# A change to a kernel

A Trainium2 kernel in raw Bass. Each change is traced through the code before it is run; then its result is given, and at the end why.

## The inputs

From the reference program:

~~~python
D_MODEL = 1024
BATCH = 1
SEQ = 256
DEPTH = 2
DEC_BATCH = 8
DEC_SEQ = 4
PAST_LEN = 1024
PAGE_SIZE = 128
HEAD_DIM = 64
A_HEADS = 6
A_BRANCHES = ((128, 1), (512, 4), (2048, 16))
A_MAX_WINDOW = 2048
B_HEADS = 10
B_KV_HEADS = 2
B_BLOCK = 256
B_TOPK = 3
Q_CHUNK = 128
C_WIDTH = 512
C_GROUP = 16
C_GROUPS = C_WIDTH // C_GROUP
C_STATE = 64
D_HEADS = 8
D_Q_LORA = 256
D_KV_LORA = 128
D_NOPE = 64
D_ROPE = 32
D_VDIM = 64
ROPE_THETA = 10000.0
P_HEADS = 8
P_NKEYS = 128
P_EXPERTS = P_NKEYS * P_NKEYS
P_DKEY = 256
P_TOPK = 16
P_CHUNK = 256
EPS = 1e-6
N_EVEN = (DEPTH + 1) // 2
N_ODD = DEPTH // 2
EVEN_IN = 3 * A_HEADS * HEAD_DIM + B_HEADS * HEAD_DIM + 2 * B_KV_HEADS * HEAD_DIM
EVEN_OUT = (A_HEADS + B_HEADS) * HEAD_DIM
ODD_IN = C_WIDTH + D_Q_LORA + D_KV_LORA + D_ROPE
ODD_OUT = C_WIDTH + D_HEADS * D_VDIM
kernel_name = 'hybrid_dilated_moba_s5_mla_peer_step'
F32 = jnp.float32
~~~

The reference program's inputs, by name, type and shape:

~~~text
x_prompt: float32 [1, 256, 1024]
x_sample: float32 [8, 4, 1024]
cache_a_k: float32 [1, 8, 1024, 6, 64]
cache_a_v: float32 [1, 8, 1024, 6, 64]
cache_b_k: float32 [1, 80, 128, 2, 64]
cache_b_v: float32 [1, 80, 128, 2, 64]
state_c_re: float32 [1, 8, 32, 64]
state_c_im: float32 [1, 8, 32, 64]
cache_d_ckv: float32 [1, 80, 128, 128]
cache_d_kpe: float32 [1, 80, 128, 32]
page_table: int32 [8, 8]
g_mix: float32 [2, 1024]
g_ffn: float32 [2, 1024]
ev_w_in: float32 [1, 1024, 2048]
ev_w_out: float32 [1, 1024, 1024]
ev_g_qa: float32 [1, 64]
ev_g_ka: float32 [1, 64]
ev_g_qb: float32 [1, 64]
ev_g_kb: float32 [1, 64]
od_w_in: float32 [1, 1024, 928]
od_w_out: float32 [1, 1024, 1024]
s5_a_re: float32 [1, 32, 64]
s5_a_im: float32 [1, 32, 64]
s5_log_dt: float32 [1, 32]
s5_b_re: float32 [1, 32, 64, 16]
s5_b_im: float32 [1, 32, 64, 16]
s5_c_re: float32 [1, 32, 16, 64]
s5_c_im: float32 [1, 32, 16, 64]
s5_d: float32 [1, 512]
s5_w_glu: float32 [1, 512, 512]
s5_b_glu: float32 [1, 512]
mla_g_cq: float32 [1, 256]
mla_g_ckv: float32 [1, 128]
mla_w_uq: float32 [1, 256, 768]
mla_w_uk: float32 [1, 128, 512]
mla_w_uv: float32 [1, 128, 512]
mla_g_qn: float32 [1, 64]
mla_g_qr: float32 [1, 32]
mla_g_kn: float32 [1, 64]
mla_g_kr: float32 [1, 32]
peer_w_q: float32 [2, 1024, 2048]
peer_k1: float32 [2, 8, 128, 128]
peer_k2: float32 [2, 8, 128, 128]
peer_u: float32 [2, 16384, 1024]
peer_v: float32 [2, 16384, 1024]
~~~

## The kernel

This version passes the check below. Parts that the changes do not touch are left out, as marked.

~~~python
import math
import numpy as np
import concourse.bass as bass
from concourse import mybir
from contextlib import ExitStack
F32 = mybir.dt.float32
F32R = mybir.dt.float32r
BF16 = mybir.dt.bfloat16
U32 = mybir.dt.uint32
I32 = mybir.dt.int32
ALU = mybir.AluOpType
ACT = mybir.ActivationFunctionType
AX = mybir.AxisListType.X
ds = bass.ds
P = 128
D = 1024
KC = D // P
SEQ, DEC_B, DEC_T = 256, 8, 4
NS = DEC_B * DEC_T
NT = SEQ + NS
TILES = ((0, P, 0), (1, P, P), (2, NS, SEQ))
PAST, PAGE = 1024, 128
PAGES = PAST // PAGE
HD = 64
AH, BH, BKV = 6, 10, 2
GQ = BH // BKV
# ... lines 27 to 32 stand in the diff
NBLK = PAST // BLK
DH, DN, DR = 8, 64, 32
DQK = DN + DR
CQ, CKV = 256, 128
SCH, SG2 = 16, 8
PH, TOPK, NK = 8, 16, 128
ROWS = 32
POOL_ROWS = 60
# ... lines 41 to 49 left out
def hidden_column(t):
    return t if t >= SEQ else t // P * P + 4 * (t % 32) + t % P // 32
def group_tokens(g):
    kind, j = g
    return [SEQ + 4 * j + i for i in range(4)] if kind == "sample" else [P * kind + 32 * i + j for i in range(4)]
# ... lines 55 to 66 left out
SCALE_AB = 1.0 / math.sqrt(HD)
SCALE_D = 1.0 / math.sqrt(DQK)
class Carver:
    def __init__(self, regions, base, size):
        self.region, self.size, self.at = regions[base], size, 0
    def skip_to(self, at):
        self.at = at
        return self
    def take(self, *shape, parts=P, dt=F32):
        n = int(np.prod(shape)) // (2 if dt is BF16 else 1)
        assert self.at + n <= self.size, (self.at, n, self.size)
        v = self.region[0:parts, self.at:self.at + n]
        self.at += n
        if dt is not F32:
            v = v.bitcast(dt)
        if len(shape) == 2:
            v = v.rearrange("p (a b) -> p a b", b=shape[1])
        if len(shape) == 3:
            v = v.rearrange("p (a b c) -> p a b c", b=shape[1], c=shape[2])
        if len(shape) == 4:
            v = v.rearrange("p (a b c d) -> p a b c d", b=shape[1], c=shape[2], d=shape[3])
        return v
# ... lines 89 to 91 left out
def build(nc, I, O, stop=4):
    ctx = ExitStack()
    with ctx:
        sems = {}
        def sem(name):
            if name not in sems:
                sems[name] = ctx.enter_context(nc.semaphore(name))
            return sems[name]
# ... lines 100 to 103 left out
        arena = {at: ctx.enter_context(nc.sbuf_tensor(name, [P, n], F32))
                 for name, at, n in (("keep", 0, R1_0), ("region1", R1_0, R1_N), ("region2", R2_0, R2_N), ("ring", RING_0, RING_N))}
        def tile_at(name, shape, at, dt=F32, parts=P):
            return nc.alloc_sbuf_tensor_at(name, [parts] + shape, dt, offset=base + 4 * at)[(slice(None),) * (1 + len(shape))]
# ... lines 108 to 111 left out
        ident = keep.take(P)
        iota = keep.take(NK)
        before = keep.take(NBLK, NBLK)
# ... lines 115 to 118 left out
        pages = keep.take(PAGES * DEC_B, parts=1, dt=I32)
# ... lines 120 to 124 left out
        PTMP = Carver(arena, RING_0, RING_N).skip_to(7600).take(P)
        r1 = Carver(arena, R1_0, R1_N)
        W_IN0 = r1.take(KC, EVEN_IN)
        r1.skip_to(0)
        KA = r1.take(4, 3, AK)
        VA = r1.take(4, AKC, 3 * P)
        OT0 = r1.take(KC, NT)
        O0 = r1.take(2, D)
        r1.skip_to(17664)
        GAIN0 = r1.take(NORMED, HD)
        r1.skip_to(0)
# ... lines 136 to 142 stand in the diff
        PTP = r2.take(2, 4, P)
        r2s = r2.at
        RS24 = r2.take(NORMED)
        r3 = Carver(arena, RING_0, RING_N)
        HTOK = r3.take(3, D)
        norm0 = Carver(arena, R2_0, R2_N).skip_to(3 * EVEN_IN + NORMED * NT)
        HTOK0 = norm0.take(3, D)
        SQ = norm0.take(NORMED, HD)
        assert norm0.at <= r2s
        r3.skip_to(0)
        TBL0 = r3.take(8, 768)
        SP_ = r3.take(2, 512)
        PP_ = r3.take(2, 512)
        r3.skip_to(0)
# ... lines 157 to 161 left out
        QBA = r3.take(3, DEC_B, 32)
        QBB = r3.take(DEC_B, 64)
        KNA = r3.take(3, NS)
        KNB = r3.take(NS)
        OS_ = r3.take(3 * P)
        SUNITS = [("a", 0), ("b", 0), ("b", 1), ("a", 1), ("b", 2), ("b", 3)]
        r2 = Carver(arena, R2_0, R2_N).skip_to(r2s + NORMED)
        MX = r2.take(2, 2)
        SUMS = r2.take(4, 2)
        RSUM = r2.take(2)
        GATE = r2.take(NBLK)
        CMP = r2.take(NBLK, NBLK)
        CMP2 = r2.take(NBLK, NBLK)
        RANK = r2.take(NBLK)
        MX1 = r2.take(2)
        SUM1 = r2.take(2)
# ... lines 178 to 185 left out
        tops = Carver(arena, R2_0, R2_N).skip_to(HB[3] + 2 * PH * NT - R2_0)
# ... lines 187 to 220 left out
        class Row:
            def __init__(self, at, end):
                self.at, self.end = at, end
            def take(self, name, *shape, parts=P, dt=F32):
                v = tile_at(name, list(shape), self.at, dt, parts)
                self.at += (int(np.prod(shape)) + 7) // 8 * 8
                assert self.at <= self.end, (name, self.at, self.end)
                return v
# ... lines 229 to 240 left out
        after = Row(lat.at - 416 - 2 * NT + (PAGES + 1) * P, HB[0] + 8192)
# ... lines 242 to 330 left out
        d_full, d_free, a_full, a_free = (sem(n) for n in ("dve_bank_full", "dve_bank_free", "act_bank_full", "act_bank_free"))
# ... lines 332 to 538 left out
        def _(pe):
            nd, na = [0], [0]
            def to_dve():
                if nd[0] >= 4:
                    pe.wait_ge(d_free, nd[0] - 3)
                nd[0] += 1
                return DB[(nd[0] - 1) % 4]
# ... lines 546 to 554 left out
            def norm(k):
                for t, rows, _ in TILES:
                    pe.wait_ge(sem("h_tok_ready"), 3 * k + t + 1)
                    for c in range(2):
                        bank = to_dve()
                        for j in range(4):
                            src = HTOK[0:rows, t, (4 * c + j) * P:(4 * c + j + 1) * P]
                            ins = pe.transpose(bank[:, j * P:j * P + rows], src, ident[0:rows, 0:rows])
                        ins.then_inc(d_full, 1)
            def prompt_attention(units, name, q_of, k_of, v_of, probs, pt):
                def scores(u):
                    pair, qt = u
                    nk = P * (qt + 1)
                    bank = to_dve()
                    for hh in range(2):
                        h = 2 * pair + hh
                        ins = pe.matmul(bank[:, hh * nk:hh * nk + nk], q_of(h, qt), k_of(h, nk), start=True, stop=True)
                    ins.then_inc(d_full, 1)
                def fill(bank):
                    for _ in range(2):
                        pe.matmul(bank[:, 0:P], ident, ident, start=True, stop=True)
                def turn(n, u):
                    pair, qt = u
                    bank = to_act()
                    fill(bank)
                    pe.wait_ge(sem(name + "_probs"), n + 1)
                    for hh in range(2):
                        for kt in range(qt + 1):
                            ins = pe.transpose(bank[:, (hh * (qt + 1) + kt) * P:(hh * (qt + 1) + kt + 1) * P],
                                               probs[:, n % 2, (hh * (qt + 1) + kt) * P:(hh * (qt + 1) + kt + 1) * P], ident)
                    ins.then_inc(a_full, 1)
                def values(n, u):
                    pair, qt = u
                    bank = to_dve()
                    fill(bank)
                    pe.wait_ge(sem(name + "_pt"), n + 1)
                    for hh in range(2):
                        ins = mm(bank[:, hh * HD:hh * HD + HD],
                                 [(pt[:, n % 2, hh * (qt + 1) + kt, :], v_of(2 * pair + hh, kt)) for kt in range(qt + 1)])
                    ins.then_inc(d_full, 1)
# ... lines 595 to 601 left out
            def turn_tokens(src, t, rows, c0, c1, signal_ring):
                for c in range(c0, c1, 4):
                    bank = signal_ring()
                    for j in range(4):
                        ins = pe.transpose(bank[:, j * P:j * P + rows], src(c + j), ident[0:rows, 0:rows])
                    ins.then_inc(a_full if signal_ring is to_act else d_full, 1)
            def out_projection(l, OT):
# ... lines 609 to 613 left out
                def prompt_half(t, n):
                    bank = to_dve()
                    mm(bank[:, :], [(OT[:, c, t * P:t * P + P], columns(c, 512 * n, 512)) for c in range(KC)]).then_inc(d_full, 1)
                def turn(t):
                    rows = TILES[t][1]
                    pe.wait_ge(sem("h_tok_ready"), 3 * (2 * l + 1) + t + 1)
                    for c in range(2):
                        bank = to_dve()
                        for j in range(4):
                            src = HTOK[0:rows, t, (4 * c + j) * P:(4 * c + j + 1) * P]
                            ins = pe.transpose(bank[:, j * P:j * P + rows], src, ident[0:rows, 0:rows])
                        ins.then_inc(d_full, 1)
# ... lines 626 to 630 left out
                bank = to_dve()
                for c in range(KC):
                    for g in range(4):
                        ins = pe.matmul(bank[NS * g:NS * g + NS, 0:256], OT[:, c, SEQ:NT], columns(c, 256 * g, 256), start=(c == 0), stop=(c == KC - 1),
                                        skip_group_check=True)
                ins.then_inc(d_full, 1)
                turn(1)
                turn(2)
            def peer(l):
                pe.wait_ge(sem("h_ready"), 6 * (2 * l + 2))
                def quad_scores(c):
                    pe.wait_ge(sem(f"keys_loaded{c // 2}"), 16 * (l + 1))
                    pe.wait_ge(sem("peer_q_ready"), 16 * l + 4 * (c + 1))
                    for t in range(2):
                        bank = to_dve()
# ... lines 646 to 648 left out
                        ins.then_inc(d_full, 1)
# ... lines 650 to 661 left out
                ins.then_inc(d_full, 1)
                def turn_route(t):
                    pe.wait_ge(sem("route_tok_ready"), 3 * l + t + 1)
                    bank = to_dve()
                    for j in range(3):
                        if t < 2:
                            ins = pe.transpose(bank[:, j * P:j * P + P], ROUTE[:, t, j, :], ident)
                        else:
                            for c in range(4):
                                R = slice(NS * c, NS * c + NS)
                                ins = pe.matmul(bank[R, j * P:j * P + NS], ROUTE[R, t, j, 0:2 * TOPK], ident[R, R], start=True, stop=True)
                    ins.then_inc(d_full, 1)
# ... lines 674 to 780 left out
            for t in range(2):
                pe.wait_ge(sem(f"x_loaded{t}"), 16)
                for c in range(2):
                    bank = to_dve()
                    for j in range(4):
                        ins = pe.transpose(bank[:, j * P:j * P + P], X[:, t, (4 * c + j) * P:(4 * c + j + 1) * P], ident)
                    ins.then_inc(d_full, 1)
            for t in range(2):
# ... lines 789 to 793 left out
                if t == 0:
                    pe.wait_ge(sem("h_tok_ready"), 3)
                    for c in range(2):
                        bank = to_dve()
                        for j in range(4):
                            ins = pe.transpose(bank[:, j * P:j * P + NS], HTOK0[0:NS, 2, (4 * c + j) * P:(4 * c + j + 1) * P], ident[0:NS, 0:NS])
                        ins.then_inc(d_full, 1)
            pe.wait_ge(sem("h_ready"), 6)
            bank = to_act()
            for c in range(KC):
                for g in range(4):
                    ins = pe.matmul(bank[NS * g:NS * g + NS, :], HT[:, c, SEQ:NT], W_IN0[:, c, 512 * g:512 * g + 512], start=(c == 0), stop=(c == KC - 1),
# ... lines 806 to 827 stand in the diff
            prompt_attention(units0, "prompt0", q0, k0, v0, PP_, PTP)
            pe.wait_ge(sem("prompt0_done"), 16)
            for t in range(2):
                turn_tokens(lambda c: O0[:, t, c * P:c * P + P], t, P, 0, 8, to_act)
            def sample_scores(kind, r):
                if kind == "a":
                    pe.wait_ge(sem("ka_loaded"), 4 * 16 * (r + 1))
                    for lo, hi in ((0, 512), (512, AK)):
                        bank = to_dve()
                        for c in range(3):
                            for i in range(4):
                                ins = pe.matmul(bank[32 * i:32 * i + 32, 0:hi - lo], QBA[:, c, 4 * r + i, :], KA[:, i, c, lo:hi], start=(c == 0), stop=(c == 2),
                                                skip_group_check=True)
                        if hi == AK:
                            ins = mm(bank[:, AK - lo:AK - lo + NS],
                                     [(QBA[:, c, 4 * r:4 * r + 4, :].rearrange("p b e -> p (b e)"), KNA[:, c, :]) for c in range(3)])
                        ins.then_inc(d_full, 1)
                else:
                    for i in range(2):
                        pe.wait_ge(sem(f"kvb_loaded{2 * (r % 2) + i}"), 16 * PAGES * (r // 2 + 1))
                    for c in range(2):
                        bank = to_dve()
# ... lines 850 to 852 left out
                        ins.then_inc(d_full, 1)
                    bank = to_dve()
                    pe.matmul(bank[:, 0:NS], QBB[:, 2 * r:2 * r + 2, :].rearrange("p b e -> p (b e)"), KNB, start=True, stop=True).then_inc(d_full, 1)
            def sample_gate(r):
                pe.wait_ge(sem("gate_ready"), r + 1)
                bank = to_dve()
                pe.matmul(bank[:, 0:NBLK], group, GATE, start=True, stop=True).then_inc(d_full, 1)
            def sample_turn(n, kind):
                pe.wait_ge(sem("sample0_exp"), n + 1)
                chunks = AKC if kind == "a" else PAGES
                for c0 in range(0, chunks + 1, 4):
                    bank = to_act()
                    for c in range(c0, min(c0 + 4, chunks + 1)):
                        w = P if c < chunks else NS
                        ins = pe.transpose(bank[0:w, (c - c0) * P:(c - c0 + 1) * P], SS_[:, n % 2, c * P:c * P + w], ident)
                    ins.then_inc(a_full, 1)
            def sample_values(n, kind, r):
                pe.wait_ge(sem("sample0_pt"), n + 1)
                bank = to_dve()
                if kind == "a":
                    pe.wait_ge(sem("va_loaded"), 4 * 16 * (r + 1))
                    for k in range(AKC + 1):
                        for i in range(4):
                            rows = slice(32 * i, 32 * i + 32)
                            p, v = (PTS[:, k, rows], VA[:, i, k, :]) if k < AKC else (PTS[0:NS, k, rows], Z[0:NS, 2, VA0:QB0])
                            ins = pe.matmul(bank[rows, 0:3 * P], p, v, start=(k == 0), stop=(k == AKC), skip_group_check=True)
                else:
                    for k in range(PAGES + 1):
                        for i in range(2):
                            rows = slice(64 * i, 64 * i + 64)
                            p, v = (PTS[:, k, rows], KVS[2 * (r % 2) + i][:, k, P:2 * P]) if k < PAGES else (PTS[0:NS, k, rows], Z[0:NS, 2, VB0:EVEN_IN])
                            ins = pe.matmul(bank[rows, 0:P], p, v, start=(k == 0), stop=(k == PAGES), skip_group_check=True)
                ins.then_inc(d_full, 1)
                pe.wait_ge(sem("sample0_sums"), n + 1)
                bank = to_dve()
                if kind == "a":
                    for h in range(AH):
                        ins = pe.matmul(bank[HD * (h % 2):HD * (h % 2) + HD, 16 * (h // 2):16 * (h // 2) + 16].rearrange("p (i t) -> p i t", t=DEC_T),
                                        OS_[:, HD * h:HD * h + HD], ident.rearrange("p (i e) -> p i e", e=32)[:, :, 4 * h:4 * h + 4], start=True, stop=True)
                else:
                    for j in range(BH):
                        g, hh = j // GQ, j % GQ
                        at = 32 * g + 4 * hh
                        ins = pe.matmul(bank[HD * (j % 2):HD * (j % 2) + HD, 8 * (j // 2):8 * (j // 2) + 8].rearrange("p (i t) -> p i t", t=DEC_T),
                                        OS_[:, HD * g:HD * g + HD], ident.rearrange("p (i e) -> p i e", e=64)[:, :, at:at + 4], start=True, stop=True)
                ins.then_inc(d_full, 1)
# ... lines 899 to 911 left out
            def odd():
# ... lines 913 to 934 left out
                for t, rows, a in TILES:
# ... lines 936 to 939 left out
                    ins.then_inc(d_full, 1)
# ... lines 941 to 951 left out
                def states_in(g):
                    for s in range(4 * g, 4 * g + 4):
                        rows = slice(32 * (s % 4), 32 * (s % 4) + 32)
                        for k in range(2):
                            bank = to_act()
                            pe.matmul(bank[:, 0:SEQ], BT[rows, k, g, :], UT[rows, g, 0:SEQ], start=True, stop=True).then_inc(a_full, 1)
# ... lines 958 to 985 left out
                ins.then_inc(d_full, 1)
# ... lines 987 to 990 left out
                def states_out(g):
# ... lines 992 to 996 left out
                    ins.then_inc(d_full, 1)
                def sample_states_out():
# ... lines 999 to 1004 left out
                    ins.then_inc(d_full, 1)
                def latent_scores(r):
# ... lines 1007 to 1010 left out
                    for lat in (True, False):
                        for c in range(2):
                            bank = to_dve()
                            for i in range(4):
                                R = slice(0, P) if lat else slice(DR * i, DR * i + DR)
# ... lines 1016 to 1018 left out
                            ins.then_inc(d_full, 1)
# ... lines 1020 to 1025 left out
                    ins.then_inc(d_full, 1)
# ... lines 1027 to 1034 left out
                def latent_values(r):
# ... lines 1036 to 1047 left out
                    pe.nop().then_inc(d_full, 1)
                def latent_out_turn(r):
                    pe.wait_ge(sem("osd_ready"), r + 1)
                    bank = to_dve()
                    pe.transpose(bank[:, 0:P], OSD, ident).then_inc(d_full, 1)
# ... lines 1053 to 1077 left out
                ins.then_inc(d_full, 1)
# ... lines 1079 to 1086 left out
        def _(act):
            nf, chain, done = [0], [0], {}
            def full():
                act.wait_ge(a_full, nf[0] + 1)
                nf[0] += 1
                return AB[(nf[0] - 1) % 4]
# ... lines 1093 to 1096 left out
            def copy_out(out, src, name):
                link(act.copy(out, src))
                act.nop().then_inc(a_free, 1)
                act.nop().then_inc(sem(name), 1)
# ... lines 1101 to 1121 left out
            def exps_prompt(units, name, src, dst, scale):
                for n in range(len(units) + 1):
                    if n < len(units):
                        pair, qt = units[n]
                        nk = P * (qt + 1)
# ... lines 1127 to 1129 left out
                        for hh in range(2):
                            ins = act.activation(dst[:, n % 2, hh * nk:hh * nk + nk], src[:, n % 2, hh * nk:hh * nk + nk], ACT.Exp,
                                                 bias=MX[:, n % 2, hh:hh + 1], scale=scale, accum_out=SUMS[:, n % 4, hh:hh + 1])
                            if hh == 0:
                                link(ins)
                        ins.then_inc(sem(name + "_probs"), 1)
                    if n >= 1:
                        pair, qt = units[n - 1]
                        bank = full()
                        w = 2 * (qt + 1) * P
                        pt = PTP if name == "prompt0" else PT_D
                        copy_out(pt[:, (n - 1) % 2, 0:2 * (qt + 1), :].rearrange("p a b -> p (a b)"), bank[:, 0:w], name + "_pt")
            def peer(l):
# ... lines 1143 to 1150 left out
                for m in range(2 * PH):
                    copy_out(QT[:, m, :], full()[:, 0:NT], "peer_q_ready")
# ... lines 1153 to 1169 left out
            for t in range(2):
                for n in range(4):
                    link(act.activation(Z[:, t, 512 * n:512 * n + 512], full()[:, :], ACT.Copy, scale=rinv[:, t:t + 1]))
                    act.nop().then_inc(a_free, 1)
                    act.nop().then_inc(sem("z_ready"), 1)
                    if (t, n) == (1, 0):
                        heads_root(0)
            bank = full()
            for g in range(4):
                link(act.copy(Z[0:NS, 2, 512 * g:512 * g + 512], bank[NS * g:NS * g + NS, :]))
            act.nop().then_inc(a_free, 1)
# ... lines 1181 to 1188 stand in the diff
            exps_prompt(units0, "prompt0", SP_, PP_, 1.0)
            for t in range(2):
                for c in range(2):
                    copy_out(OT0[:, 4 * c:4 * c + 4, t * P:t * P + P], full()[:, :].rearrange("p (j n) -> p j n", n=P), "ot0_prompt")
            for n in range(len(SUNITS) + 1):
                if n >= 1:
                    chunks = AKC if SUNITS[n - 1][0] == "a" else PAGES
                    for c0 in range(0, chunks + 1, 4):
# ... lines 1197 to 1237 left out
            def odd():
                norm(2)
                for k in range(2):
                    copy_out(BT[:, k, :, :].rearrange("p a b -> p (a b)"), full()[:, :], "s5_bt_ready")
                act.wait_ge(sem("odd_small_loaded"), 16 * 16)
                for t, rows, a in TILES:
                    if t < 2:
                        copy_out(Z2[:, t, :], full()[:, 0:416], "z2_ready")
# ... lines 1246 to 1250 left out
                for m in range(4):
                    copy_out(UT[:, m, :], full()[:, 0:NT], "ut_ready")
# ... lines 1253 to 1256 left out
                def states_in(g):
                    for q in range(4):
                        for k in range(2):
                            copy_out(BU[g][:, k, q, :], full()[:, 0:SEQ], "bu_ready")
# ... lines 1261 to 1264 left out
                for t, rows, a in TILES:
                    for n in range(2):
                        copy_out(Q[0:rows, t, 4 * n:4 * n + 4, :].rearrange("p a b -> p (a b)"), full()[0:rows, 0:384], "qkv_ready")
                    copy_out(KR[0:rows, t, :], full()[0:rows, :], "qkv_ready")
                    copy_out(VD[0:rows, t, :], full()[0:rows, :], "qkv_ready")
# ... lines 1270 to 1277 left out
                for t, rows, a in TILES:
                    for dst in (QCT, KCT):
                        if dst is KCT and t == 2:
                            continue
                        for c in range(2):
                            copy_out(dst[:, 4 * c:4 * c + 4, a:a + rows], full()[0:DQK, :].rearrange("p (j n) -> p j n", n=P)[:, :, 0:rows], "qct_ready")
                units = [(p, qt) for p in range(4) for qt in range(2)]
                exps_prompt(units, "prompt1", S_D, P_D, SCALE_D)
                for t in range(2):
                    copy_out(OT1[:, 4:8, t * P:t * P + P], full()[:, :].rearrange("p (j n) -> p j n", n=P), "ot1_prompt")
# ... lines 1288 to 1315 left out
                link(act.copy(OT1[:, 4:8, SEQ:NT], bank[:, :].rearrange("p (j n) -> p j n", n=P)[:, :, 0:NS]))
# ... lines 1317 to 1324 left out
        def _(dve):
            nf, chain = [0], [0]
            def full():
                dve.wait_ge(d_full, nf[0] + 1)
                nf[0] += 1
                return DB[(nf[0] - 1) % 4]
            def free():
                dve.nop().then_inc(d_free, 1)
            def step(ins):
                chain[0] += 1
                ins.then_inc(sem("dve_step"), 1)
            def settle():
                dve.wait_ge(sem("dve_step"), chain[0])
            def link(ins):
                step(ins)
# ... lines 1340 to 1346 left out
            def STT(out, a, s, b, op0, op1):
                link(dve.scalar_tensor_tensor(out=out, in0=a, scalar=s, in1=b, op0=op0, op1=op1))
            def norm(k):
# ... lines 1350 to 1357 left out
                for t, rows, a in TILES:
                    for c in range(2):
                        bank = full()
                        TT(HT[:, 4 * c:4 * c + 4, a:a + rows], bank[:, :].rearrange("p (j n) -> p j n", n=P)[:, :, 0:rows],
                           bc(gain[:, k, 4 * c:4 * c + 4], 2, rows), ALU.mult)
                        free()
                        say("h_ready")
            def prompt_attention(units, name, scores, tables, out, scale):
                def first(n):
                    pair, qt = units[n]
                    nk = P * (qt + 1)
                    bank = full()
                    s = scores[:, n % 2, 0:2 * nk]
                    if n >= 2:
                        dve.wait_ge(sem(name + "_probs"), n - 1)
                    tables(s, bank, pair, qt, nk)
                    free()
                    link(dve.tensor_reduce(MX[:, n % 2, :], s.rearrange("p (h k) -> p h k", h=2), AX, ALU.max, negate=True))
                    if scale != 1.0:
                        TS(MX[:, n % 2, :], MX[:, n % 2, :], scale, None, ALU.mult)
                    say(name + "_scores")
                def second(n):
                    pair, qt = units[n]
                    dve.wait_ge(sem(name + "_probs"), n + 1)
                    link(dve.reciprocal(RSUM, SUMS[:, n % 4, :]))
                    bank = full()
                    TT(out[:, qt, pair * P:pair * P + P].rearrange("p (h d) -> p h d", h=2), bank[:, 0:P].rearrange("p (h d) -> p h d", h=2),
                       bc(RSUM, 2, HD), ALU.mult)
                    free()
# ... lines 1387 to 1392 left out
            def add_to_x(l):
                def prompt_half(t, n):
                    bank = full()
                    TT(X[:, t, 512 * n:512 * n + 512], X[:, t, 512 * n:512 * n + 512], bank[:, :], ALU.add)
                    free()
# ... lines 1398 to 1407 left out
                def turned(t):
                    rows, a = TILES[t][1:]
                    for c in range(2):
# ... lines 1411 to 1413 left out
                        free()
# ... lines 1415 to 1426 left out
                free()
# ... lines 1428 to 1431 left out
            def top16(values, rest, top, index, groups):
                for g in groups:
                    step(dve.max(top(g)[:, 0:8], values(g)))
                settle()
                for g in groups:
                    step(dve.match_replace(rest(g), top(g)[:, 0:8], values(g), NEG))
                    step(dve.max_index(index(g)[:, 0:8], top(g)[:, 0:8], values(g)))
                settle()
                for g in groups:
                    step(dve.max(top(g)[:, 8:16], rest(g)))
                settle()
                for g in groups:
                    step(dve.max_index(index(g)[:, 8:16], top(g)[:, 8:16], rest(g)))
# ... lines 1445 to 1522 left out
            def peer(l):
# ... lines 1524 to 1554 left out
                for t in range(3):
# ... lines 1556 to 1568 left out
                    else:
                        link(dve.memset(I1B[:, t, :], 0.0))
                        for c in range(4):
                            R = slice(NS * c, NS * c + NS)
# ... lines 1573 to 1653 left out
            def turned(t):
                rows, a = TILES[t][1:]
                for c in range(2):
# ... lines 1657 to 1659 left out
                    free()
# ... lines 1661 to 1672 left out
            TT(PTMP, ident, iota, ALU.mult)
            step(dve.tensor_reduce(pcol, PTMP, AX, ALU.add))
            link(dve.tensor_copy(ident16, ident))
            TT(PTMP[:, 0:2 * NS], ident[:, 0:2 * NS], ident[:, 2 * NS:], ALU.add)
            TT(ident32, PTMP[:, 0:NS], PTMP[:, NS:2 * NS], ALU.add)
            dve.wait_ge(sem("gain0_loaded"), 16)
            half = NORMED // 2
            for t, rows, a in TILES:
                R = slice(0, rows)
                dve.wait_ge(sem("z_ready"), 4 * (t + 1))
                parts = ((0, half, Z[R, t, 0:half * HD]), (half, NORMED, Z[R, t, QB0:QB0 + half * HD]))
                for lo, hi, z in parts:
                    TT(SQ[R, lo:hi, :].rearrange("p h d -> p (h d)"), z, z, ALU.mult)
                link(dve.tensor_reduce(RS24[R], SQ[R], AX, ALU.add))
                TS(RS24[R], RS24[R], 1.0 / HD, EPS, ALU.mult, ALU.add)
                link(dve.reciprocal(RS24[R], RS24[R]))
                say("heads_var")
                dve.wait_ge(sem("heads_rinv"), t + 1)
                for lo, hi, z in parts:
                    zh = z.rearrange("p (h d) -> p h d", d=HD)
                    TT(zh, zh, bc(RS24[R, lo:hi], 2, HD), ALU.mult)
# ... lines 1694 to 1700 stand in the diff
            prompt_attention([(p, qt) for p in range(8) for qt in range(2)], "prompt0", SP_, tables0, O0, 1.0)
            link(dve.memset(QBA, 0.0))
# ... lines 1703 to 1716 stand in the diff
            def sample_first(n, kind, r):
                S = SS_[:, n % 2]
                if kind == "a":
                    for lo, hi in ((0, 512), (512, AK + NS)):
                        bank = full()
                        STT(S[:, lo:hi], bank[:, 0:hi - lo], SCALE_AB, TBLA[:, r, lo:hi], ALU.mult, ALU.add)
                        free()
                else:
                    for c in range(2):
                        bank = full()
                        step(dve.tensor_reduce(GATE[:, 2 * c:2 * c + 2], bank[:, :].rearrange("p (n k) -> p n k", k=BLK), AX, ALU.add))
                        STT(S[:, 512 * c:512 * c + 512], bank[:, :], SCALE_AB, TBLB[:, 512 * c:512 * c + 512], ALU.mult, ALU.add)
                        free()
# ... lines 1730 to 1732 left out
                    STT(S[:, PAST:PAST + NS], bank[:, 0:NS], SCALE_AB, TBLBN[:, r, :], ALU.mult, ALU.add)
                    free()
                    bank = full()
                    link(dve.tensor_copy(GATE, bank[:, 0:NBLK]))
                    free()
                    mine, other = bc(GATE, 2, NBLK), bc(GATE, 1, NBLK)
                    step(dve.tensor_tensor(CMP, other, mine, ALU.is_equal))
# ... lines 1740 to 1749 left out
            def sample_second(n, kind, r):
# ... lines 1751 to 1756 left out
                free()
                say("sample0_sums")
                bank = full()
                if kind == "a":
                    link(dve.tensor_copy(OT0[:, 0:3, SEQ + 16 * r:SEQ + 16 * r + 16], bank[:, 0:48].rearrange("p (c n) -> p c n", c=3)))
                else:
                    link(dve.tensor_copy(OT0[:, 3:8, SEQ + 8 * r:SEQ + 8 * r + 8], bank[:, 0:40].rearrange("p (c n) -> p c n", c=5)))
                free()
# ... lines 1765 to 1782 left out
            def odd():
# ... lines 1784 to 1787 left out
                for t, rows, a in TILES:
                    R = slice(0, rows)
                    dve.wait_ge(sem("z2_ready"), t + 1)
                    TT(SQL[R, 0:416], Z2[R, t, :], Z2[R, t, :], ALU.mult)
                    for k, (lo, hi) in enumerate(spans):
                        step(dve.tensor_reduce(ST8[R, t, k:k + 1], SQL[R, lo:hi], AX, ALU.add))
# ... lines 1794 to 1799 left out
                    for k, (lo, hi) in enumerate(spans):
                        STT(Z2[R, t, lo:hi], Z2[R, t, lo:hi], ST8I[R, t, k:k + 1], GROW[R, lo:hi], ALU.mult, ALU.mult)
# ... lines 1802 to 1807 left out
                    free()
                    say("latents_turned")
                for t, rows, a in TILES:
                    R = slice(0, rows)
# ... lines 1812 to 1836 left out
                    say("qk_ready")
                TS(CBD[:, 1], CBD[:, 1], -1.0, None, ALU.mult)
                dve.wait_ge(sem("qct_ready"), 10)
                link(dve.tensor_scalar(QG, QCT[0:DN, :, SEQ:NT], GKNP, None, ALU.mult))
                say("qg_ready")
                for k in range(DH):
                    step(dve.tensor_copy(QPE[0:DR, :, k, :], QCT[DN:DQK, k, SEQ:NT].rearrange("p (b t) -> p b t", t=DEC_T)))
                settle()
                for i in range(1, 4):
                    step(dve.tensor_copy(QPE[DR * i:DR * i + DR], QPE[0:DR]))
                settle()
                def tables1(s, bank, pair, qt, nk):
                    at = 0 if qt == 0 else P
                    sh = s.rearrange("p (h k) -> p h k", h=2)
                    TT(sh, bank[:, 0:2 * nk].rearrange("p (h k) -> p h k", h=2), bc(TBLD[:, at:at + nk], 1, 2), ALU.add)
                prompt_attention([(p, qt) for p in range(4) for qt in range(2)], "prompt1", S_D, tables1, O1, SCALE_D)
                dve.wait_ge(sem("ut_ready"), 4)
                def turns_of(g):
                    return [E[g // 2][:, k, 4 * (g % 2):4 * (g % 2) + 4, :] for k in range(2)]
                def states_turn(g):
                    dve.wait_ge(sem("bu_ready"), 8 * (g + 1) + 4 * (g // 2))
                    cmul(XR, turns_of(g), [BU[g][:, k] for k in range(2)], T12, conj=True)
                def states_scan(g):
                    for k in range(2):
                        for q in range(4):
                            step(dve.tensor_tensor_scan(T12[k][:, q, :], par[7][:, 4 * g + q:4 * g + q + 1].broadcast_to([P, SEQ]),
                                                        XR[k][:, q, :], 0.0, ALU.mult, ALU.add))
                    settle()
                def states_turn_back(g):
                    cmul([BU[g][:, k] for k in range(2)], turns_of(g), T12, XR)
                    for k in range(2):
                        step(dve.tensor_copy(LASTP[:, k, 4 * g:4 * g + 4], BU[g][:, k, :, SEQ - 1]))
                    settle()
                    say("quarter_ready")
                def sample_states():
# ... lines 1872 to 1874 left out
                    for n in range(DEC_T):
                        now = [BUS[:, k, :, n:NS:DEC_T] for k in range(2)]
# ... lines 1877 to 1881 left out
                    for k in range(2):
                        step(dve.tensor_copy(LASTS[:, k], BUS[:, k, :, DEC_T - 1:NS:DEC_T]))
                    settle()
                    say("samples_ready")
                def out_of_states(g):
                    bank = full()
                    STT(Y[:, g, 0:SEQ], UT[:, g, 0:SEQ], DSKIP[:, g:g + 1], bank[:, 0:SEQ], ALU.mult, ALU.add)
                    free()
                    say("y_ready")
                def out_of_sample_states():
                    bank = full()
                    for g in range(4):
                        STT(Y[:, g, SEQ:NT], UT[:, g, SEQ:NT], DSKIP[:, g:g + 1], bank[:, NS * g:NS * g + NS], ALU.mult, ALU.add)
                    free()
                    say("y_ready")
                def absorbed_queries():
# ... lines 1898 to 1900 left out
                    link(dve.tensor_copy(RKN[0:NS], bc(ST8I[0:NS, 2, 8:16], 2, DEC_T)))
                    bank = full()
                    link(dve.tensor_copy(QABS.rearrange("p b h t -> p h b t"), bank[:, 0:DH * NS].rearrange("p (h b t) -> p h b t", h=DH, t=DEC_T)))
                    free()
                    say("qabs_ready")
                def latent_scores(r):
                    for c in range(2):
                        bank = full()
                        TT(S_SD[:, 512 * c:512 * c + 512], RK[r][:, 512 * c:512 * c + 512], bank[:, :], ALU.mult)
                        free()
                    for c in range(2):
                        bank = full()
                        TT(S_SD[:, 512 * c:512 * c + 512], S_SD[:, 512 * c:512 * c + 512], bank[:, :], ALU.add)
                        free()
# ... lines 1915 to 1919 left out
                    free()
# ... lines 1921 to 1924 left out
                def latent_out(r):
# ... lines 1926 to 1929 left out
                    free()
                    say("osd_ready")
                def latent_out_turned(r):
                    bank = full()
                    link(dve.tensor_copy(CT[:, :, 16 * r:16 * r + 16].rearrange("p h (i t) -> p i h t", t=DEC_T),
                                         bank[:, 0:P].rearrange("p (i h t) -> p i h t", i=4, t=DEC_T)))
                    free()
# ... lines 1937 to 1978 left out
def lay_out(x):
# ... lines 1980 to 2033 left out
    row = np.stack([p // 32, p % DEC_T])
# ... lines 2035 to 2045 left out
    for h in range(nh):
        fn = a_bias if h < AH else b_bias
        for qt in range(2):
            nk = P * (qt + 1)
# ... lines 2050 to 2058 left out
    for p in range(P):
# ... lines 2060 to 2065 left out
        i, g, hh, t = p // 64, (p % 64) // 32, (p % 32) // 4, p % 4
# ... lines 2067 to 2108 left out
    ins = {n: nc.dram_tensor(f"in_{n}", a.shape, mybir.dt.from_np(a.dtype), kind="ExternalInput").ap() for n, a in arrays.items()}
# ... lines 2110 to 2119 left out
~~~

## The check

Each version is built for the chip and then run in the instruction-level simulator with its race detector on. The run must end, and the outputs must be finite and agree with the reference within bounds. A version can fail by a data race, a semaphore race, a deadlock, NaN or inf, wrong values, a read of memory that it has not written, or a refusal by the build. The simulator fills memory that was never written with NaN and refuses most reads of bytes that still belong to an earlier tile.

## Change 1, to the kernel above

~~~diff
--- before.py
+++ after.py
@@ -27,6 +27,7 @@
 NORMED = 2 * AH + BH + BKV
 EVEN_IN, ODD_IN = 2048, 928
 VA0, QB0, KB0, VB0 = 768, 1152, 1792, 1920
+SLOTS = NORMED // 2 + 1
 AK = 640
 AKC = AK // P
 BLK = 256
@@ -136,7 +137,8 @@
         W_OUT = r1.take(KC, D)
         r2 = Carver(arena, R2_0, R2_N)
         Z = r2.take(3, EVEN_IN)
-        QKT = r2.take(NORMED, NT, parts=HD)
+        QKP = r2.take(SLOTS, NT)
+        r2.skip_to(3 * EVEN_IN + NORMED * NT)
         KVB = r2.take(2, PAGES, 2 * P)
         KVB2 = Carver(arena, R2_0, R2_N).skip_to(3 * EVEN_IN).take(2, PAGES, 2 * P)
         KVS = [KVB[:, 0], KVB[:, 1], KVB2[:, 0], KVB2[:, 1]]
@@ -806,22 +808,31 @@
                                     skip_group_check=True)
             ins.then_inc(a_full, 1)
             pe.wait_ge(sem("const_loaded"), 48)
-            def normed_col(h):
-                return h * HD if h < 2 * AH else QB0 + (h - 2 * AH) * HD
             for t, rows, a in TILES:
                 pe.wait_ge(sem("heads_normed"), t + 1)
-                for c in range(NORMED // 4):
+                for c in range(0, SLOTS, 4):
                     bank = to_act()
-                    for j in range(4):
-                        col = normed_col(4 * c + j)
-                        ins = pe.transpose(bank[0:HD, j * P:j * P + rows], Z[0:rows, t, col:col + HD], ident[0:rows, 0:rows])
+                    for s in range(c, min(c + 4, SLOTS)):
+                        out = bank[:, (s - c) * P:(s - c) * P + rows]
+                        if s < SLOTS - 1:
+                            col = s * P if s < AH else QB0 + (s - AH) * P
+                            ins = pe.transpose(out, Z[0:rows, t, col:col + P], ident[0:rows, 0:rows])
+                        else:
+                            for g in range(BKV):
+                                ins = pe.matmul(out[HD * (1 - g):HD * (1 - g) + HD, :], Z[0:rows, t, KB0 + HD * g:KB0 + HD * g + HD], ident[0:rows, 0:rows],
+                                                start=True, stop=True)
                     ins.then_inc(a_full, 1)
-            pe.wait_ge(sem("qkt_ready"), 18)
+            pe.wait_ge(sem("qkt_ready"), 12)
             units0 = [(p, qt) for p in range(8) for qt in range(2)]
+            def half_of(h):
+                return slice(HD * (h % 2), HD * (h % 2) + HD)
             def q0(h, qt):
-                return QKT[:, h if h < AH else 2 * AH + h - AH, qt * P:qt * P + P]
+                return QKP[half_of(h), h // 2 if h < AH else AH + (h - AH) // 2, qt * P:qt * P + P]
             def k0(h, nk):
-                return QKT[:, AH + h if h < AH else 2 * AH + BH + (h - AH) // GQ, 0:nk]
+                if h < AH:
+                    return QKP[half_of(h), AH // 2 + h // 2, 0:nk]
+                same = (h - AH) // GQ == h % 2
+                return QKP[half_of(h), SLOTS - 2 if same else SLOTS - 1, 0:nk]
             def v0(h, kt):
                 col = VA0 + h * HD if h < AH else VB0 + (h - AH) // GQ * HD
                 return Z[:, kt, col:col + HD]
@@ -1181,8 +1192,9 @@
             act.nop().then_inc(sem("z_ready"), 4)
             heads_root(1)
             for t, rows, a in TILES:
-                for c in range(NORMED // 4):
-                    copy_out(QKT[:, 4 * c:4 * c + 4, a:a + rows], full()[0:HD, :].rearrange("p (j n) -> p j n", n=P)[:, :, 0:rows], "qkt_ready")
+                for c in range(0, SLOTS, 4):
+                    n = min(4, SLOTS - c)
+                    copy_out(QKP[:, c:c + n, a:a + rows], full()[:, 0:n * P].rearrange("p (j n) -> p j n", n=P)[:, :, 0:rows], "qkt_ready")
                 if t == 0:
                     heads_root(2)
             units0 = [(p, qt) for p in range(8) for qt in range(2)]
@@ -1694,7 +1706,7 @@
                     TT(zh, zh, GAIN0[R, lo:hi, :], ALU.mult)
                 say("heads_normed")
             dve.wait_ge(sem("tbl0_loaded"), 16)
-            dve.wait_ge(sem("qkt_ready"), 18)
+            dve.wait_ge(sem("qkt_ready"), 12)
             def tables0(s, bank, pair, qt, nk):
                 at = 0 if qt == 0 else 256
                 STT(s, bank[:, 0:2 * nk], SCALE_AB, TBL0[:, pair, at:at + 2 * nk], ALU.mult, ALU.add)
@@ -1703,14 +1715,13 @@
             link(dve.memset(QBB, 0.0))
             for h in range(AH):
                 half_ = slice(64 * (h % 2), 64 * (h % 2) + 64)
-                step(dve.tensor_copy(QBA[half_, h // 2, :, 4 * h:4 * h + 4], QKT[:, h, SEQ:NT].rearrange("p (b t) -> p b t", t=DEC_T)))
-                step(dve.tensor_copy(KNA[half_, h // 2, :], QKT[:, AH + h, SEQ:NT]))
+                step(dve.tensor_copy(QBA[half_, h // 2, :, 4 * h:4 * h + 4], QKP[half_, h // 2, SEQ:NT].rearrange("p (b t) -> p b t", t=DEC_T)))
+                step(dve.tensor_copy(KNA[half_, h // 2, :], QKP[half_, AH // 2 + h // 2, SEQ:NT]))
             for j in range(BH):
                 g, hh = j // GQ, j % GQ
                 step(dve.tensor_copy(QBB[64 * g:64 * g + 64, :, 32 * g + 4 * hh:32 * g + 4 * hh + 4],
-                                     QKT[:, 2 * AH + j, SEQ:NT].rearrange("p (b t) -> p b t", t=DEC_T)))
-            for g in range(BKV):
-                step(dve.tensor_copy(KNB[64 * g:64 * g + 64, :], QKT[:, 2 * AH + BH + g, SEQ:NT]))
+                                     QKP[64 * (j % 2):64 * (j % 2) + 64, AH + j // 2, SEQ:NT].rearrange("p (b t) -> p b t", t=DEC_T)))
+            step(dve.tensor_copy(KNB, QKP[:, SLOTS - 2, SEQ:NT]))
             settle()
             say("q_spread")
             dve.wait_ge(sem("tbls_loaded"), 48)
~~~

### Trace

**Step 1. The hunks.**
- Constants: `SLOTS = NORMED // 2 + 1` = 24 // 2 + 1 = 13.
- Memory: `QKT` [64, 24, 288] becomes `QKP` [128, 13, 288]. `skip_to(3 * EVEN_IN + NORMED * NT)` follows, before `KVB`.
- PE fill: 64-column transposes become 128-column ones. Slot 12 is two matmuls, and act banks per tile go from 6 to 4.
- PE readers: the wait drops from 18 to 12, and `q0`/`k0` index by half and slot.
- ACT: `copy_out` covers 4, 4, 4, 1 slots on 128 partitions and increments `qkt_ready`.
- DVE: the wait drops from 18 to 12, and the copies to `QBA`, `KNA`, `QBB`, `KNB` read `QKP`.

**Step 2. Space.**
`Z` ends at 3·2048 = 6144. `QKP` takes 13·288 = 3744 words and ends at 9888. `QKT` took 6912 and ended at 13056, and the skip puts `KVB` at that same 13056. The later addresses do not move.

**Step 3. Does the KVB2 load meet QKP?**
`KVB2` covers 6144..10240 on all partitions. It overlapped `QKT` slots 0 to 14 before and covers all of `QKP` now. The wait of its DMA is left out. The old DVE spread read `QKT[:, 0, SEQ:NT]` inside that range after `prompt_attention`, so a load ordered behind the old readers had to come after `q_spread` or later. The new reads, `KNB` included, all stand before `settle()` and `say("q_spread")`. Whether another buffer used partitions 64..127 of this range is not printed, and nothing is concluded from that.

**Step 4. Slot contents.**
- s = 0: col 0, A query heads 0 and 1.
- s = 3: col 384, A keys 0 and 1.
- s = 5: cols 640..767.
- s = 6: col 1152, B queries 0 and 1.
- s = 10: cols 1664..1791.
- s = 11: col 1792 = `KB0`, key group 0 in partitions 0..63 and group 1 in 64..127.
- s = 12: g = 0 writes `out[64:128]` and g = 1 writes `out[0:64]`, so the groups are swapped.

The slot 12 matmul has lhsT [rows, 64] and rhs the identity [rows, rows], giving [64, rows], the transpose. Both matmuls contract from partition 0, so they share a row position, and their outputs lie in different quadrants. `start=True` clears only the quadrants written. Nothing is lost there.

**Step 5. Counts and banks.**
`range(0, 13, 4)` gives 0, 4, 8, 12, so 4 banks per tile and 12 over three tiles. ACT runs the same range and increments `qkt_ready` 12 times, which matches both waits. Each side takes its bank from its own running count modulo 4, so dropping 6 uses shifts both alike. For c = 12, n = 1 and ACT reads `full()[:, 0:128]`. For tile 2 it reads columns 0:32 of each slot, exactly what PE wrote on all 128 partitions. No unwritten PSUM is read.

**Step 6. Indices of the readers.**
- h = 0: q slot 0 low half, k slot 3 low half.
- h = 5: q slot 2 high, k slot 5 high.
- h = 6: group 0, h % 2 = 0, slot 11 low, which is group 0.
- h = 7: group 0, high half, slot 12 high, which is group 0.
- h = 12: group 1, low half, slot 12 low, which is group 1.
- h = 15: group 1, high, slot 11 high, which is group 1; q slot 6 + 9 // 2 = 10, high.

The values are correct, and q and k start on the same partition in each matmul.

**Step 7. DVE copies.**
`QBA` and `KNA` go half to matching half. `QBB` for j = 1 reads partitions 64..127 of slot 6 and writes 0..63. For j = 5 (g = 1) it reads slot 8, high, and writes 64..127. Single-input copies of 64 partitions starting at 0 or 64 are also what the old code made when it moved data from 0 to 64. `KNB` takes slot 11, whose halves are groups 0 and 1 in order. These hold.

**Step 8. Which array rows do the score matmuls use?**
In `scores(u)`, one `bank = to_dve()` serves both heads: `pe.matmul(bank[:, hh * nk:hh * nk + nk], q_of(h, qt), k_of(h, nk), ...)`. Before, both heads read partitions 0..63, hence the same row groups, and the second matmul streamed behind the first.

Now `half_of(h)` sends hh = 0 to partitions 0..63 and hh = 1 to 64..127. For unit 0 (pair 0, qt 0), nk = 128: head 0 is row tile 0 into columns 0..127 of `DB[k]`, and head 1 is row tile 64 into columns 128..255 of the same bank. Both outputs cover partitions 0..127, all four quadrants.

Unit 1 has nk = 256, so columns 0..255 and 256..511, again one 2 KiB bank. The last unit (pair 7, qt 1) does the same with heads 14 and 15.

**Step 9. Does anything order the two writes?**
Between the two matmuls there is no wait; the only increment is `ins.then_inc(d_full, 1)` after the second. The Trainium skill's TensorE page says that matmuls with distinct row groups run concurrently, starting about 4 ns apart. Its in-order completion keeps the single increment sound, but it does not separate the streams. The PSUM page states that different row tiles may not access one PSUM bank at the same time, that software must synchronise them, and that two such writes into one bank × quadrant raise the collision error at 4 or more fp32 columns. Here there are 128 or 256 columns. Disjoint columns do not help, because the conflict is by bank × quadrant.

**Step 10. Is there such a pattern elsewhere in the printed code?**
`turn_route` uses `ROUTE[R, ...]` with output `bank[R, ...]`, so each row tile has its own quadrant. `states_in` moves over row tiles 32·(s % 4) but takes a new `to_act()` bank for every matmul. `sample_values` mixes K = 128 and K = 32, whose row groups overlap. None of these puts disjoint row tiles into the same bank × quadrant with nothing ordering them. `scores` is a new case.

**Step 11. Neighbours.**
`fill(bank)` and the probability transposes contract over all 128 rows and overlap both halves. The next unit's scores use another bank. The conflict stays inside each of the 16 prompt units.

**Step 12. Weighing.**
Sizes, counts, slot contents and half selection all close. The one fault is the pair of unsynchronised writes to one PSUM bank from row tiles 0 and 64, expected at the first unit of `prompt0` on every schedule. The remaining doubt is whether the detector models row-tile concurrency; if it does not, the values come out right. The forecast is a PSUM bank conflict.

Verdict before the run: it fails with a data race (chance of passing: 33 in 100).

### Result

The version failed with a data race.

~~~text
PsumBankConflict: PSUM bank conflict (core 0): PE WRITE(bank2) and the earlier PE WRITE(bank2) both use PSUM bank 2, partitions 0-31, and nothing orders them: the earlier instruction is PE instruction #163 and engine PE is only synchronized with PE instructions through #162. PSUM collision: two Tensor Engine matmuls from different row tiles (stationary operands at SBUF partitions 0 and 64, tiling mode 64x128) write the same PSUM bank quadrant (partitions 0-127 and 0-127) without ordering. The PE array runs different row tiles of one tiling mode concurrently; on trn2 this is NRT error 1004 (PSUM_COLLISION) at 4 or more fp32 columns per matmul and silently wrong sums at 1-2 columns.
Prior Instruction I-8191 :  PE Matmult wait:S[dve_bank_free]>=3 out=[dt.float32@bank2_set:[[512, 128], [1, 128]]] in=[dt.float32@region2_set+7008:[[19000, 64], [1, 128]], dt.float32@region2_set+6144:[[19000, 64], [1, 128]]] start_tensor_calc=True stop_tensor_calc=True tile_size=(64, 128) tile_position=(0, 0) 
Current Instruction I-8192 :  PE Matmult out=[dt.float32@bank2_set+128:[[512, 128], [1, 128]]] in=[dt.float32@region2_set+1223008:[[19000, 64], [1, 128]], dt.float32@region2_set+1222144:[[19000, 64], [1, 128]]] start_tensor_calc=True stop_tensor_calc=True tile_size=(64, 128) tile_position=(64, 0)  update:S[dve_bank_full]++1
~~~

## Trying a fix

Steps 8 and 9 found this: PE #163 (I-8191, row tile 0) and I-8192 (row tile 64) both write bank2. The repair needs a completion wait between the heads in `scores`, keeping both in the single bank that `tables` reads.

~~~diff
--- before.py
+++ after.py
@@ -565,4 +565,5 @@
                         ins.then_inc(d_full, 1)
             def prompt_attention(units, name, q_of, k_of, v_of, probs, pt):
+                heads = [0]
                 def scores(u):
                     pair, qt = u
@@ -572,4 +573,8 @@
                         h = 2 * pair + hh
                         ins = pe.matmul(bank[:, hh * nk:hh * nk + nk], q_of(h, qt), k_of(h, nk), start=True, stop=True)
+                        if hh == 0:
+                            heads[0] += 1
+                            ins.then_inc(sem(name + "_head"), 1)
+                            pe.wait_ge(sem(name + "_head"), heads[0])
                     ins.then_inc(d_full, 1)
                 def fill(bank):
~~~

Each first matmul raises `name + "_head"` on completion, and PE waits for that exact count before the second head's write, so the two row tiles are ordered in all 16 units. The next increment follows the wait, so counts cannot run ahead, and `d_full` is unchanged. The risks are two more semaphores against the limit and a fault hidden later, such as the left-out wait of the `KVB2` load. Both look small. Chance of passing: 88 in 100.

The patched version passed the check.

The run confirms that the wait on `name + "_head"` orders the two writes and that the two added semaphores fit; the patched version was not run on a chip. The patch cures the fault but adds more order than needed. In `prompt0` the order is needed, because the two heads write one bank from different row tiles. But the patch also makes the 8 units of `prompt1` wait, where `QCT` and `KCT` are filled from `[0:DQK]` and likely share one row tile.

## Why change 1 failed

The deciding rule is in the message and on the PSUM page of the Trainium skill: different row tiles of one tiling mode run concurrently and must not write one bank × quadrant together, whatever their columns. Before the change, `QKT` had `parts=HD`, so both heads used partitions 0..63, one row tile, where queue order suffices.

A chip would be harmed: that page measured error 1004 from 4 fp32 columns, and here there are 128 or 256 (the failing version was not run on a chip).

The trace in hindsight. Steps 8 and 9 decided it, and they hold. The bank number can be recounted: `dve_bank_free` >= 3 marks the seventh use, after four banks of `X` and two of `HTOK0`. Also recounted, and standing: 13 slots, 9888, 13056, 12 increments, and slots 11 and 12 for heads 6, 7, 12 and 15. Step 3 rested on left-out lines, the DMA wait for `KVB2`; the patched version keeps that layout and raised no report in the simulator. Step 12's doubt whether the detector models row-tile concurrency is settled: it does. Step 10 could speak only for printed lines.

To carry over. When a repacking moves matmul operands from one partition half to both, list for each PSUM bank the start partitions of the operands of all matmuls that write it without a wait between. Disjoint columns do not separate disjoint row tiles in one bank × quadrant.
